# A change to a kernel

A Trainium2 kernel in raw Bass. Each change is traced through the code before it is run; then its result is given, and at the end why.

## The inputs

From the reference program:

~~~python
D_MODEL = 1024
BATCH = 1
SEQ = 512
DEPTH = 1
DEC_BATCH = 1
DEC_SEQ = 64
PAST_LEN = 512
CHUNK = 64
HEAD_DIM = 64
SWA_HEADS = 8
SWA_KV_HEADS = 2
SWA_GROUP = SWA_HEADS // SWA_KV_HEADS
WINDOW = 128
WINDOW_CHUNKS = WINDOW // CHUNK
SB_HEADS = 8
SB_BLOCK = 128
N_BUCKETS = 32
MAX_DISTANCE = 128
D_FF = 4 * D_MODEL
EPS = 1e-6
NEG_INF = -1e30
SWA_Q = SWA_HEADS * HEAD_DIM
SWA_KV = SWA_KV_HEADS * HEAD_DIM
SB_W = SB_HEADS * HEAD_DIM
D_IN = SWA_Q + 2 * SWA_KV + 3 * SB_W + 2 * D_MODEL
SPLITS = (SWA_Q, SWA_Q + SWA_KV, SWA_Q + 2 * SWA_KV, SWA_Q + 2 * SWA_KV + SB_W,
          SWA_Q + 2 * SWA_KV + 2 * SB_W, SWA_Q + 2 * SWA_KV + 3 * SB_W)
kernel_name = "streaming_swa_sink_stickbreak_hybrid_step"
_drawn_inputs = setup_inputs
def setup_inputs(seed: int = 0) -> dict:
    key = jax.random.key(seed)
    ks = jax.random.split(key, 20)
    f = jnp.float32
    def nrm(k, shape, scale):
        return jax.random.normal(k, shape, f) * scale
    swa_cache = min(WINDOW, PAST_LEN)
    return {
        "x_prompt": nrm(ks[0], (BATCH, SEQ, D_MODEL), 1.0),
        "x_sample": nrm(ks[1], (DEC_BATCH, DEC_SEQ, D_MODEL), 1.0),
        "cache_swa_k": nrm(ks[2], (DEPTH, DEC_BATCH, swa_cache, SWA_KV_HEADS, HEAD_DIM), 1.0),
        "cache_swa_v": nrm(ks[3], (DEPTH, DEC_BATCH, swa_cache, SWA_KV_HEADS, HEAD_DIM), 1.0),
        "cache_sb_k": nrm(ks[4], (DEPTH, DEC_BATCH, PAST_LEN, SB_HEADS, HEAD_DIM), 1.0),
        "cache_sb_v": nrm(ks[5], (DEPTH, DEC_BATCH, PAST_LEN, SB_HEADS, HEAD_DIM), 1.0),
        "rel_bias_table": nrm(ks[6], (N_BUCKETS, SWA_HEADS), 0.1),
        "g_norm1": 1.0 + nrm(ks[7], (DEPTH, D_MODEL), 0.05),
        "w_in": nrm(ks[8], (DEPTH, D_MODEL, D_IN), D_MODEL ** -0.5),
        "swa_sinks": nrm(ks[9], (DEPTH, SWA_HEADS), 0.5),
        "w_proj_a": nrm(ks[10], (DEPTH, SWA_Q, D_MODEL), SWA_Q ** -0.5),
        "w_proj_b": nrm(ks[11], (DEPTH, SB_W, D_MODEL), SB_W ** -0.5),
        "w_out": nrm(ks[12], (DEPTH, D_MODEL, D_MODEL), D_MODEL ** -0.5),
        "g_norm2": 1.0 + nrm(ks[13], (DEPTH, D_MODEL), 0.05),
        "w_up": nrm(ks[14], (DEPTH, D_MODEL, D_FF), D_MODEL ** -0.5),
        "w_down": nrm(ks[15], (DEPTH, D_FF, D_MODEL), D_FF ** -0.5),
        "g_final": 1.0 + nrm(ks[16], (D_MODEL,), 0.05),
    }
def setup_inputs(seed=0):
    import zlib
    import numpy as np
    out = dict(_drawn_inputs(seed))
    spreads = {}
    factors = {'cache_sb_k': 2.857, 'rel_bias_table': 8.0, 'swa_sinks': 8.0}
    for name, (base, spread) in spreads.items():
        noise = np.random.default_rng([zlib.crc32(name.encode()), seed]).standard_normal(out[name].shape)
        drawn = base * np.exp(spread * noise) if base else spread * noise
        out[name] = __import__('jax').numpy.asarray(drawn.astype(out[name].dtype))
    for name, factor in factors.items():
        out[name] = (out[name] * factor).astype(out[name].dtype)
    return out
~~~

## The kernel

This version passes the check below. Parts that the changes do not touch are left out, as marked.

~~~python
from contextlib import ExitStack
import numpy as np
import concourse.bass as bass
from concourse import mybir
F32 = mybir.dt.float32
F32R = mybir.dt.float32r
BF16 = mybir.dt.bfloat16
I32 = mybir.dt.int32
ALU = mybir.AluOpType
ACT = mybir.ActivationFunctionType
P = 128
D = 1024
KT = D // P
SEQ, NEW = 512, 64
TOK = SEQ + NEW
HALF = TOK // 2
TT = SEQ // P
PAST, WIN, CH = 512, 128, 64
HD, SBH, SWH, KVH = 64, 8, 8, 2
# ... lines 20 to 24 left out
QKV = 18
QA, KA, VA, QB, KB, VB = 0, 4, 5, 6, 10, 14
# ... lines 27 to 29 left out
SBW = 1408
# ... lines 31 to 33 left out
def build(nc, x_prompt, x_sample, cache_swa_k, cache_swa_v, cache_sb_k, cache_sb_v, rel_table, g1, w_in, sinks,
          w_pa, w_pb, w_out, g2, w_up, w_down, gf, consts, onehot, y_prompt, y_sample, p_swa_k, p_swa_v,
          p_sb_k, p_sb_v, s_swa_k, s_swa_v, s_sb_k, s_sb_v):
    with ExitStack() as ctx:
        def sem(name):
            return ctx.enter_context(nc.semaphore(name))
        base = -(-nc.sbuf_base // 64) * 64
        def at(name, shape, dt, off):
            return nc.alloc_sbuf_tensor_at(name, shape, dt, offset=base + off)
        top = [0]
        def keep(name, shape, dt=F32):
            size = int(np.prod(shape[1:])) * (2 if dt == BF16 else 4)
            t = at(name, shape, dt, top[0])
# ... lines 47 to 53 left out
        xoff = top[0]
# ... lines 55 to 74 left out
        wk = top[0]
        def work(name, shape, off, dt=F32):
            return at(name, shape, dt, wk + off)
        qkvT = work("qkvT", [P, QKV, TOK], 0)
        sp_hi = work("sp_hi", [P, SBW], 32256, F32R)
        sp_lo = work("sp_lo", [P, SBW], 37888, F32R)
        oa_hi = work("oa_hi", [P, 4, TOK], 43520, F32R)
        oa_lo = work("oa_lo", [P, 4, TOK], 43520 + 9216, F32R)
        gate = work("gate", [P, KT, TOK], 43520)
        m_a = work("m_a", [P, KT, TOK], 61952)
        ob_hi = work("ob_hi", [P, 4, TOK], 80384, F32R)
# ... lines 86 to 94 stand in the diff
        kR = work("kR", [P, TT + 1, 512], 80384)
        ckR = work("ckR", [P, 4, 512], 90624)
        bias = work("bias", [P, SWH, 2 * P], 61952)
        s_sw = work("s_sw", [P, 2, 2, 2 * P], 70144)
        pT = work("pT", [P, 2, 4, P], 74240)
        ka_st = work("ka_st", [HD, KVH, KEYS], 80384)
        vaR = work("vaR", [P, 6, P], 86016)
        kaR = work("kaR", [P, 2, P], 93440)
        ckaR = work("ckaR", [P, P], 94464)
        frow = work("frow", [SWH, RELS], 94976)
        oneh = work("oneh", [NB, RELS], 97024)
# ... lines 106 to 121 left out
        pan = ctx.enter_context(nc.psum_tensor("pan", [P, 2, 2, 512], F32))
        att = ctx.enter_context(nc.psum_tensor("att", [P, 4, 512], F32))
        x_spill = nc.dram_tensor("x_spill", [P, KT, TOK], F32, kind="Internal").ap()
        toep = nc.dram_tensor("toep", [SWH, P, RELS], F32, kind="Internal").ap()
        raw_in = [sem("raw_in0"), sem("raw_in1")]
        w_hi_ready, w_lo_ready = sem("w_hi_ready"), sem("w_lo_ready")
        tile_out = sem("tile_out")
        tile_taken = sem("tile_taken")
        x_in, xs_in = [sem("x_in0"), sem("x_in1")], sem("xs_in")
        ident_in, grow_in, const_in = sem("ident_in"), sem("grow_in"), sem("const_in")
        consts_ready = sem("consts_ready")
        gcol_out, gcol_ready = sem("gcol_out"), sem("gcol_ready")
        xT_out, xT_ready, h_hi_ready, h_ready = sem("xT_out"), sem("xT_ready"), sem("h_hi_ready"), sem("h_ready")
        ss_ready, ss_out, mean_ready, root_ready, rtok_ready = sem("ss_ready"), sem("ss_out"), sem("mean_ready"), sem("root_ready"), sem("rtok_ready")
        rrep_ready, rms_out, rms_ready = sem("rrep_ready"), sem("rms_out"), sem("rms_ready")
        spilled = sem("spilled")
        frow_out, frow_ready, toep_out, bias_in = sem("frow_out"), sem("frow_ready"), sem("toep_out"), sem("bias_in")
        ca_in = sem("ca_in")
        va_out, va_rows = sem("va_out"), sem("va_rows")
        sw_staged, sc_out, max_ready = sem("sw_staged"), sem("sc_out"), sem("max_ready")
        negm_ready, snk_ready, exp_ready, den_ready, rden_ready = sem("negm_ready"), sem("snk_ready"), sem("exp_ready"), sem("den_ready"), sem("rden_ready")
        p_ready, pT_out, pT_ready, swo_out, swo_hi, swo_taken = sem("p_ready"), sem("pT_out"), sem("pT_ready"), sem("swo_out"), sem("swo_hi"), sem("swo_taken")
        rows_out, vrows_ready, krows_ready = sem("rows_out"), sem("vrows_ready"), sem("krows_ready")
# ... lines 145 to 151 stand in the diff
        sq_ready, sq_added, h2_hi_ready, h2_ready = sem("sq_ready"), sem("sq_added"), sem("h2_hi_ready"), sem("h2_ready")
        uf_ready, u_hi_ready, u_ready = sem("uf_ready"), sem("u_hi_ready"), sem("u_ready")
        xo_out, xo_ready, gf_in, y_ready_v, y_ready_a = sem("xo_out"), sem("xo_ready"), sem("gf_in"), sem("y_ready_v"), sem("y_ready_a")
        zero_ready, newton = sem("zero_ready"), sem("newton")
        stored = sem("stored")
        def sw_cols(t):
            return slice(0, WIN + NEW) if t == TT else slice(P, 2 * P) if t == 0 else slice(0, 2 * P)
        def proj_tile(n):
            return 4 * (n // 4) + 2 * (n % 2) + (n // 2) % 2
        def halves(ap):
            return ap.rearrange("p (h t) -> p h t", h=2)
# ... lines 163 to 166 left out
        def first_panel(b):
            return b * 4 + 2
        def slot4(j):
            return (j + 2) % 4
        BANK = {"A": 0, "B": 512, "C": 1024}
        PROMPT_W = {"A": 512, "B": 512, "C": 384}
        SAMPLE_W = {"A": 512, "B": 512, "C": 256}
        PROMPT_KB = {0: (0, 0, 0, 512), 1: (2, 1024, 128, 384), 2: (1, 512, 256, 256), 3: (1, 768, 256, 256)}
        SAMPLE_KB = {0: (0, 0), 1: (0, 256), 2: (1, 512), 3: (1, 768), 4: (2, 1024)}
        PROMPT_ORDER, SAMPLE_ORDER = "BCA", "CBA"
# ... lines 177 to 179 left out
        def _(sp_):
            def load(slot, d, view, free):
                if free is not None:
                    sp_.wait_ge(w_lo_ready, free)
                for h in range(2):
                    sp_.dma_start(raw[:, slot, 4 * h:4 * h + 4, :], view(h)).then_inc(raw_in[slot], 16)
            def wide(w, c):
                v = w.rearrange("(k p) n -> p k n", p=P)
                return lambda h: v[:, 4 * h:4 * h + 4, bass.ts(c, 256)]
# ... lines 189 to 191 left out
            for part in range(2):
                cols = slice(part * D // 2, (part + 1) * D // 2)
# ... lines 194 to 205 left out
            sp_.dma_start(bias[:], bass.AP(toep.tensor, P - 1, [[RELS - 1, P], [P * RELS, SWH], [1, 2 * P]])).then_inc(bias_in, 16)
# ... lines 207 to 215 left out
            for rows, prompt, sample in ((kaR[:, 0, :], p_swa_k, None), (vaR[:, TT - 1, :], p_swa_v, None)):
                sp_.dma_start(prompt, rows).then_inc(stored, 16)
# ... lines 218 to 229 left out
            for rows, prompt, sample in ((kR, p_sb_k, s_sb_k), (vR, p_sb_v, s_sb_v)):
                sp_.dma_start(prompt.rearrange("(t p) n -> p t n", p=P), rows[:, 0:TT, :]).then_inc(stored, 16)
                sp_.dma_start(sample, rows[0:NEW, TT, :]).then_inc(stored, 16)
            with sp_.Fori(0, 3) as i:
# ... lines 234 to 239 left out
            sp_.wait_ge(sbo_taken, 10)
# ... lines 241 to 245 left out
            with sp_.Fori(0, 4) as c:
                for d in range(4):
                    load(1 - d % 2, None, (lambda h, c=c, d=d: w_up.rearrange("(k p) n -> p k n", p=P)
                                           [:, 4 * h:4 * h + 4, bass.ts(c * 4 + d, 256)]), c * 16 + 48 + 2 * d)
                for d in range(4):
                    load(1 - d % 2, None, (lambda h, c=c, d=d: w_down.rearrange("(c k p) n -> c p k n", p=P, k=KT)
                                           [bass.ds(c, 1), :, 4 * h:4 * h + 4, d * 256:(d + 1) * 256]
                                           .rearrange("c p k n -> (c p) k n")), c * 16 + 56 + 2 * d)
            for t in range(TT):
                sp_.wait_ge((y_ready_v, y_ready_a)[t % 2], t // 2 + 1)
                sp_.dma_start(y_prompt[t * P:(t + 1) * P, :], x_out[:, t, :]).then_inc(stored, 16)
            sp_.wait_ge(y_ready_v, 3)
            sp_.dma_start(y_sample, x_out[0:NEW, TT, :]).then_inc(stored, 16)
            sp_.wait_ge(stored, (6 + 4 + TT + 1) * 16)
        @block.gpsimd
        def _(pool):
            def split(slot, rs, j, ready):
                pool.wait_ge(w_hi_ready, ready)
                nc.gpsimd.tensor_tensor(w_lo[:, slot, :, :], raw[:, rs, :, j * P:(j + 1) * P],
# ... lines 265 to 279 stand in the diff
        @block.scalar
        def _(act):
            def round_w(panel, j, loads):
                act.wait_ge(raw_in[1 - j // 2], loads * 32)
                act.wait_ge(tile_out, 2 * panel - 6)
                nc.scalar.activation(w_hi[:, slot4(j), :, :], raw[:, 1 - j // 2, :, (j % 2) * P:(j % 2 + 1) * P],
                                     ACT.Copy).then_inc(w_hi_ready, 1)
            def round_at(n):
                act.wait_ge(raw_in[n // 2 % 2], (n // 4 + 1) * 32)
                act.wait_ge(tile_out, 2 * n - 6)
                nc.scalar.activation(w_hi[:, n % 4, :, :], raw[:, n // 2 % 2, :, (n % 2) * P:(n % 2 + 1) * P], ACT.Copy).then_inc(w_hi_ready, 1)
            def round_next(b, j):
                round_w(first_panel(b) + 4 + j, j, b + 2 + (j // 2))
# ... lines 293 to 311 left out
            for k in range(KT):
                act.wait_ge(xT_ready, k + 1)
                nc.scalar.activation(a_hi[:, k, :], xT[:, k, :], ACT.Copy, scale=gcol[:, k:k + 1]).then_inc(h_hi_ready, 1)
                if k in (1, 3, 5, 7):
                    squares(k // 2, (TT, 0, 1, 2)[k // 2])
                if k in (4, 6):
                    act.wait_ge(raw_in[0], 32)
                    nc.scalar.activation(w_hi[:, k // 2 - 2, :, :], raw[:, 0, :, (k // 2 - 2) * P:(k // 2 - 1) * P], ACT.Copy).then_inc(w_hi_ready, 1)
# ... lines 320 to 324 left out
            nc.scalar.activation(frow[:], pan[0:SWH, 1, 0, 0:RELS], ACT.Copy).then_inc(frow_ready, 1)
            act.wait_ge(raw_in[1], 32)
            for j in range(2):
                nc.scalar.activation(w_hi[:, 2 + j, :, :], raw[:, 1, :, j * P:(j + 1) * P], ACT.Copy).then_inc(w_hi_ready, 1)
            for n in range(4, 11):
                round_at(n)
            for i in range(2):
                for q in range(2):
                    def g(n):
                        return i * 10 + (5 * q + n)
                    def exps(n):
# ... lines 336 to 338 left out
                        for e in range(2):
                            nc.scalar.activation(s_sw[0:w, r, e, ks], s_sw[0:w, r, e, ks], ACT.Exp, bias=negm[0:w, r, e:e + 1],
                                                 accum_out=den[0:w, r, e:e + 1])
                        nc.scalar.activation(snk[0:w, r, :], snk[0:w, r, :], ACT.Exp).then_inc(exp_ready, 1)
                    def take_pT(n):
                        t, r = SW_ORDER[n], (5 * q + n) % 2
                        act.wait_ge(pT_out, g(n) + 1)
                        if t == TT:
                            for kb, kn in ((0, P), (1, NEW)):
                                last = nc.scalar.activation(pT[0:kn, r, 2 * kb:2 * kb + 2, 0:NEW],
                                                            att[0:kn, 2, kb * 256:kb * 256 + 256].rearrange("p (e n) -> p e n", e=2)[:, :, 0:NEW], ACT.Copy)
                        else:
                            lo = 256 if t == 0 else 0
                            last = nc.scalar.activation(pT[:, r, lo // P:, :].rearrange("p a n -> p (a n)"), att[:, 2, lo:], ACT.Copy)
# ... lines 353 to 368 left out
            for j in range(4):
                act.wait_ge(ckT_out, j + 1)
                nc.scalar.activation(cKT[:, j, :], att[:, 2 + j % 2, :], ACT.Copy).then_inc(ckT_ready, 1)
            round_at(21)
            for t in range(TT + 1):
                n = width(t)
                act.wait_ge(rows_out, TT + 2 + t)
                nc.scalar.activation(vR[0:n, t, :], att[0:n, t % 2, :], ACT.Copy).then_inc(vrows_ready, 1)
            def sb_logs(u, order, wid):
                for n, bank in enumerate(order):
                    cs = slice(BANK[bank], BANK[bank] + wid[bank])
                    act.wait_ge(nabs_ready, u * 3 + n + 1)
                    nc.scalar.activation(sp[:, cs], sp[:, cs], ACT.Exp).then_inc(e_ready, 1)
                    if n:
                        ln(u, n - 1, order, wid)
                ln(u, 2, order, wid)
            def ln(u, n, order, wid):
                cs = slice(BANK[order[n]], BANK[order[n]] + wid[order[n]])
                act.wait_ge(e_ready, u * 3 + n + 1)
                nc.scalar.activation(sp[:, cs], sp[:, cs], ACT.Ln, bias=1.0).then_inc(l_ready, 1)
            def sb_weights(u, order, wid):
                for n, bank in enumerate(order):
# ... lines 391 to 411 stand in the diff
                    round_next(i + 5, 2 * q)
                    if q == 0 and with_gates:
# ... lines 414 to 425 stand in the diff
                nc.scalar.activation(a_hi[:, proj_tile(n), :], mg[:, n % 2, 1, :], ACT.Copy).then_inc(m_hi_ready, 1)
                if n % 2:
                    round_next(9, n // 2)
            for n in range(KT):
                act.wait_ge(tile_taken, 2 * (first_panel(10) + n) + 2)
                nc.scalar.activation(h_hi[:, n, :], xT[:, n, :], ACT.Copy, scale=gcol[:, KT + n:KT + n + 1]).then_inc(h2_hi_ready, 1)
                act.wait_ge(sq_added, n + 1)
                nc.scalar.activation(sq[:, n % 2, :], xT[:, n, :], ACT.Square).then_inc(sq_ready, 1)
                round_next(10 + n // 4, n % 4)
            def root(n):
                act.wait_ge(mean_ready, n)
                nc.scalar.activation(rtok[:, 0:TT + 1], ss[:, 0:TT + 1], ACT.Sqrt).then_inc(root_ready, 1)
            def up_body(c, i, norm=False):
                for j in range(4):
# ... lines 440 to 443 left out
                    nc.scalar.activation(a_hi[:, i * 4 + j, :], up_f[:, j % 2, :], ACT.Copy).then_inc(u_hi_ready, 1)
# ... lines 445 to 447 left out
            with act.Fori(0, 3) as c:
                with act.Fori(0, 2) as i:
                    for j in range(4):
                        round_next(c * 4 + i + 14, j)
                with act.Fori(0, 2) as i:
                    up_body(c + 1, i)
            act.preload_act_table(ACT.Sqrt)
            for n in range(KT):
                if n < 4:
                    round_next(26, n)
                act.wait_ge(tile_taken, 2 * (first_panel(26) + n) + 2)
# ... lines 459 to 463 left out
            for t in (1, 3):
                nc.scalar.activation(x_out[:, t, :], x_out[:, t, :], ACT.Copy, scale=rtok[:, t:t + 1]).then_inc(y_ready_a, 1)
        @block.vector
        def _(dve):
# ... lines 468 to 484 left out
            def h_low(k):
                dve.wait_ge(h_hi_ready, k + 1)
                dve.wait_ge(xT_ready, k + 1)
                nc.vector.scalar_tensor_tensor(out=a_lo[:, k, :], in0=xT[:, k, :], scalar=gcol[:, k:k + 1],
                                               in1=a_hi[:, k, :].bitcast(F32), op0=ALU.mult, op1=ALU.subtract).then_inc(h_ready, 1)
# ... lines 490 to 496 left out
            def token_rms(n, spread=True):
# ... lines 498 to 506 left out
                nc.vector.scalar_tensor_tensor(out=rtok[:, cols], in0=corr[:, cols], scalar=1.5, in1=rtok[:, cols],
                                               op0=ALU.add, op1=ALU.mult).then_inc(rtok_ready, 1)
# ... lines 509 to 516 left out
            nc.vector.tensor_scalar(ss[:, 0:TT + 1], ss[:, 0:TT + 1], 1.0 / D, EPS, ALU.mult, ALU.add).then_inc(mean_ready, 1)
# ... lines 518 to 551 left out
            for i in range(2):
                for q in range(2):
                    def g(n):
                        return i * 10 + (5 * q + n)
                    def scores(n):
# ... lines 557 to 570 left out
                        nc.vector.tensor_tensor(snk[0:w, r, :], negm[0:w, r, :], ns, ALU.subtract).then_inc(snk_ready, 1)
                    def norm(n):
# ... lines 573 to 575 left out
                        nc.vector.tensor_tensor(den[0:w, r, :], den[0:w, r, :], snk[0:w, r, :], ALU.add).then_inc(den_ready, 1)
# ... lines 577 to 582 left out
                    def outputs(n):
# ... lines 584 to 589 left out
                        for e in range(2):
                            cols = oa_hi[e * HD:(e + 1) * HD, i * 2 + q, c0:c0 + w]
                            last = nc.vector.tensor_tensor(oa_lo[e * HD:(e + 1) * HD, i * 2 + q, c0:c0 + w],
                                                           att[0:HD, 3, e * P:e * P + w], cols.bitcast(F32), ALU.subtract)
# ... lines 594 to 622 left out
            def sb_sums(u, order, wid):
                for n, bank in enumerate(order):
                    w = wid[bank]
                    cs = slice(BANK[bank], BANK[bank] + w)
                    dve.wait_ge(z_out, u * 3 + (n + 1))
                    nc.vector.tensor_scalar(sp[:, cs].bitcast(I32), att[:, BANK[bank] // 512, 0:w].bitcast(I32), SIGN, None,
                                            ALU.bitwise_or).then_inc(nabs_ready, 1)
                for n, bank in enumerate(order):
                    w = wid[bank]
                    cs = slice(BANK[bank], BANK[bank] + w)
                    dve.wait_ge(l_ready, u * 3 + (n + 1))
                    nc.vector.scalar_tensor_tensor(out=sp[:, cs], in0=att[:, BANK[bank] // 512, 0:w], scalar=0.0, in1=sp[:, cs],
                                                   op0=ALU.max, op1=ALU.add).then_inc(sp_ready, 1)
                    dve.wait_ge(sp_ready, u * 3 + (n + 1))
                    nc.vector.tensor_copy(sp_hi[:, cs], sp[:, cs]).then_inc(sp_hi_ready, 1)
                    dve.wait_ge(sp_hi_ready, u * 3 + (n + 1))
                    nc.vector.tensor_tensor(sp_lo[:, cs], sp[:, cs], sp_hi[:, cs].bitcast(F32), ALU.subtract).then_inc(sp_split, 1)
            for u in range(2):
                sb_sums(u, SAMPLE_ORDER, SAMPLE_W)
                for n in range(4 * u, 4 * u + 4):
                    dve.wait_ge(tile_out, 2 * first_panel(4) + n + 1)
                    nc.vector.tensor_copy(halves(m_a[:, proj_tile(n), :]), pan_out(n % 2)).then_inc(tile_taken, 1)
                dve.wait_ge(sbo_hi, u + 1)
# ... lines 646 to 671 stand in the diff
                                        ALU.subtract).then_inc(m_ready, 1)
            dve.wait_ge(ma_gated, KT)
            dve.wait_ge(gate_ready, 2 * KT)
            for n in range(KT):
                dve.wait_ge(tile_out, 2 * first_panel(9) + n + 1)
                nc.vector.tensor_tensor(halves(mg[:, n % 2, 0, :]), pan_out(n % 2), halves(gate[:, proj_tile(n), :]), ALU.mult).then_inc(tile_taken, 1)
                dve.wait_ge(tile_taken, 2 * first_panel(9) + n + 1)
                nc.vector.tensor_tensor(mg[:, n % 2, 1, :], mg[:, n % 2, 0, :], m_a[:, proj_tile(n), :], ALU.add).then_inc(mf_ready, 1)
                if n:
                    m_low(n - 1)
            m_low(KT - 1)
            nc.vector.memset(sq_sum[:], 0.0).then_inc(sq_added, 2)
            dve.wait_ge(x_back, 16)
            for n in range(KT):
                dve.wait_ge(tile_out, 2 * (first_panel(10) + n) + 2)
                nc.vector.tensor_tensor(halves(xT[:, n, :]), pan_out(n % 2), halves(xT[:, n, :]), ALU.add).then_inc(tile_taken, 2)
                dve.wait_ge(h2_hi_ready, n + 1)
                nc.vector.scalar_tensor_tensor(out=h_lo[:, n, :], in0=xT[:, n, :], scalar=gcol[:, KT + n:KT + n + 1],
                                               in1=h_hi[:, n, :].bitcast(F32), op0=ALU.mult, op1=ALU.subtract).then_inc(h2_ready, 1)
                dve.wait_ge(sq_ready, n + 1)
                dve.wait_ge(sq_added, n + 2)
                nc.vector.tensor_tensor(sq_sum[:], sq_sum[:], sq[:, n % 2, :], ALU.add).then_inc(sq_added, 1)
            def mean(n):
                dve.wait_ge(ss_out, n)
                nc.vector.tensor_scalar(ss[:, 0:TT], att[:, 0, 0:TT], 1.0 / D, EPS, ALU.mult, ALU.add)
                nc.vector.tensor_scalar(ss[0:NEW, TT:TT + 1], att[0:NEW, 0, TT:TT + 1], 1.0 / D, EPS, ALU.mult, ALU.add).then_inc(mean_ready, 1)
            mean(1)
            token_rms(2)
            def up_body(c, i):
                for j in range(4):
                    dve.wait_ge(tile_out, 2 * (first_panel(c * 4 + i + 12) + j) + 2)
                    nc.vector.tensor_tensor(halves(up_t[:, j % 2, :]), pan_out(j % 2), halves(rms[:]), ALU.mult).then_inc(tile_taken, 2)
                    dve.wait_ge(tile_taken, 2 * (first_panel(c * 4 + i + 12) + j) + 2)
# ... lines 705 to 707 left out
                    nc.vector.tensor_tensor(a_lo[:, i * 4 + j, :], up_f[:, j % 2, :], a_hi[:, i * 4 + j, :].bitcast(F32),
                                            ALU.subtract).then_inc(u_ready, 1)
            for i in range(2):
                up_body(0, i)
            with dve.Fori(0, 3) as c:
                with dve.Fori(0, 2) as i:
                    for j in range(4):
                        dve.wait_ge(tile_out, 2 * (first_panel(c * 4 + i + 14) + j) + 2)
                        nc.vector.tensor_tensor(halves(xT[:, i * 4 + j, :]), pan_out(j % 2), halves(xT[:, i * 4 + j, :]), ALU.add).then_inc(tile_taken, 2)
                with dve.Fori(0, 2) as i:
# ... lines 718 to 727 left out
            for n in range(KT):
                dve.wait_ge(tile_out, 2 * (first_panel(26) + n) + 2)
                nc.vector.tensor_tensor(halves(xT[:, n, :]), pan_out(n % 2), halves(xT[:, n, :]), ALU.add).then_inc(tile_taken, 2)
                dve.wait_ge(sq_ready, KT + n + 1)
                dve.wait_ge(sq_added, 11 + n)
                nc.vector.tensor_tensor(sq_sum[:], sq_sum[:], sq[:, n % 2, :], ALU.add).then_inc(sq_added, 1)
# ... lines 734 to 743 left out
        def _(pe):
            def mm3(out, wh, wl, xh, xl, first, last):
                for n, (w, x) in enumerate(((wh, xh), (wh, xl), (wl, xh))):
                    for h in range(2):
                        got = nc.tensor.matmul(out[:, h, 0:HALF], w, x[:, h * HALF:(h + 1) * HALF],
                                               start=first and n == 0, stop=last and n == 2)
                return got
            def panel(number, slot, buf, hi, lo, ks=range(KT), part=(0, KT), ready=None, taken=True):
                if part[0] == 0:
                    pe.wait_ge(w_lo_ready, number + 1)
                    if taken:
                        pe.wait_ge(tile_taken, 2 * number - 2)
                for n in range(*part):
# ... lines 757 to 759 left out
                    got = mm3(pan[:, buf, :, :], w_hi[:, slot, k, :], w_lo[:, slot, k, :], hi[:, k, :], lo[:, k, :], n == 0, n == KT - 1)
                if part[1] == KT:
                    got.then_inc(tile_out, 2)
            def half_panel(number, c2, slot, hi, lo, last=None):
                if c2 == 0:
                    pe.wait_ge(w_lo_ready, number + 1)
                pe.wait_ge(tile_taken, 2 * number - 1 + c2)
                for k in range(4):
                    if last and k == 3:
                        pe.wait_ge(*last)
                    got = mm3(pan[:, c2, :, :], w_hi[:, slot, 4 * c2 + k, :], w_lo[:, slot, 4 * c2 + k, :], hi[:, k, :], lo[:, k, :], k == 0, k == 3)
                got.then_inc(tile_out, 1)
            pe.wait_ge(ident_in, 16)
            for k in range(KT):
# ... lines 774 to 777 left out
                for t in range(TT + 1):
# ... lines 779 to 781 left out
                    got = nc.tensor.transpose(att_wide(k % 2)[:, t * P:t * P + n], x_rows[0:n, t, k * P:(k + 1) * P], ident[0:n, 0:n])
                got.then_inc(xT_out, 1)
# ... lines 784 to 789 left out
            def spread_rms(n, rep):
                pe.wait_ge(rrep_ready, n)
                for t in range(TT + 1):
                    w = width(t)
                    got = nc.tensor.matmul(att_wide(0)[:, t * P:t * P + w], rep[0:w, t, :], ident[0:w, 0:w], start=True, stop=True)
                got.then_inc(rms_out, 1)
# ... lines 796 to 814 left out
            for i in range(2):
                for q in range(2):
                    def g(n):
                        return i * 10 + (5 * q + n)
                    def scores(n):
# ... lines 820 to 826 left out
                        for e in range(2):
                            got = nc.tensor.matmul(att[0:w, r, e * 256 + ks.start:e * 256 + ks.stop],
                                                   (qkvT[0:HD], qa_odd)[e][:, 2 * i + q, t * P:t * P + w], ka_st[:, i, k0:k0 + ks.stop - ks.start], start=True, stop=True)
                        got.then_inc(sc_out, 1)
                    def key_blocks(t):
                        return [(0, TT, P), (1, TT + 1, NEW)] if t == TT else [(1, 0, P)] if t == 0 else [(0, t - 1, P), (1, t, P)]
                    def transpose_p(n):
# ... lines 834 to 838 left out
                        for kb, _, kn in key_blocks(t):
                            for e in range(2):
                                c = (2 * kb + e) * P
                                got = nc.tensor.transpose(att[0:kn, 2, c:c + w], s_sw[0:w, r, e, kb * P:kb * P + kn], ident[0:w, 0:w])
                        got.then_inc(pT_out, 1)
                    def values(n):
# ... lines 845 to 849 left out
                        for m, (kb, vt, kn) in enumerate(blocks):
                            got = nc.tensor.matmul(att[0:HD, 3, 0:256].rearrange("p (e n) -> p e n", e=2)[:, :, 0:w],
                                                   vaR[0:kn, vt, i * HD:(i + 1) * HD], pT[0:kn, r, 2 * kb:2 * kb + 2, 0:w], start=m == 0, stop=m == len(blocks) - 1)
                        got.then_inc(swo_out, 1)
# ... lines 854 to 876 left out
            def rows(first, t, bank):
                n = width(t)
                for f in range(4):
                    got = nc.tensor.transpose(att[0:n, bank, f * P:(f + 1) * P], qkvT[:, first + f, t * P:t * P + n], ident[:])
                got.then_inc(rows_out, 1)
# ... lines 882 to 888 left out
            for j in range(4):
                if j >= 2:
                    pe.wait_ge(ckT_ready, j - 1)
                for k in range(4):
                    got = nc.tensor.transpose(att[:, 2 + j % 2, k * P:(k + 1) * P], ckR[:, k, j * P:(j + 1) * P], ident[:])
                got.then_inc(ckT_out, 1)
# ... lines 895 to 901 left out
            def acc(out, lhsT, rhs, start=False, stop=False):
                return nc.tensor.matmul(out, lhsT, rhs, start=start, stop=stop, skip_group_check=True)
            def sample_scores(u):
                rows = slice(u * HD, (u + 1) * HD)
                acc(att[:, 2, 0:4 * NEW], ident_b[:], smask[:], start=True)
                for h in range(4):
                    got = acc(att[0:NEW, 2, h * NEW:(h + 1) * NEW], qkvT[rows, KB + h, SEQ:TOK], qkvT[rows, QB + h, SEQ:TOK], stop=h == 3)
                got.then_inc(z_out, 1)
                for kbs in ((2, 3), (0, 1)):
                    for kb in kbs:
                        bank, c = SAMPLE_KB[kb]
                        for h in range(4):
                            got = acc(att[:, bank, c % 512 + h * NEW:c % 512 + (h + 1) * NEW], cKT[rows, h, kb * P:(kb + 1) * P],
                                      qkvT[rows, QB + h, SEQ:TOK], start=kb % 2 == 0 and h == 0, stop=kb % 2 == 1 and h == 3)
                    got.then_inc(z_out, 1)
            def tails(u, order, banks):
                for n, bank in enumerate(order):
                    pe.wait_ge(sp_split, u * 3 + (n + 1))
                    for out, terms in banks[bank]:
                        for m, (matrix, lo, c, w) in enumerate(terms):
                            for part in (sp_hi, sp_lo):
                                got = acc(out[:, lo:lo + w], matrix[:], part[:, c:c + w], stop=m == len(terms) - 1 and part is sp_lo)
                    got.then_inc(tail_out, 1)
            sample_tails = {bank: [] for bank in "ABC"}
            for kb in (4, 3, 2, 1, 0):
                bank, c = SAMPLE_KB[kb]
                sample_tails["ABC"[bank]].append((att[:, bank, c % 512:c % 512 + 256],
                                                  [(suffix if k2 == kb else neg_ones, 0, SAMPLE_KB[k2][1], 256) for k2 in range(kb, 5)]))
            prompt_tails = {bank: [] for bank in "ABC"}
            for kb in (3, 2, 1, 0):
                bank, c, q0, w = PROMPT_KB[kb]
                prompt_tails["ABC"[bank]].append((att[:, bank, c % 512:c % 512 + w],
                                                  [(suffix if k2 == kb else neg_ones, PROMPT_KB[k2][2] - q0, PROMPT_KB[k2][1], PROMPT_KB[k2][3])
                                                   for k2 in range(kb, 4)]))
            for u in range(2):
# ... lines 937 to 940 left out
                else:
                    pe.wait_ge(a_ready, 3)
                sample_scores(u)
                half_panel(18 + 2 * u, 0, slot4(2 * u), oa_hi, oa_lo)
                half_panel(18 + 2 * u, 1, slot4(2 * u), oa_hi, oa_lo)
                half_panel(19 + 2 * u, 0, slot4(2 * u + 1), oa_hi, oa_lo)
                tails(u, SAMPLE_ORDER, sample_tails)
                half_panel(19 + 2 * u, 1, slot4(2 * u + 1), oa_hi, oa_lo)
                pe.wait_ge(a_ready, 3 * u + 3)
                if u:
                    pe.wait_ge(sbo_taken, u)
                for h in range(4):
                    c = (2 * h + u) * HD
                    for kb in range(5):
                        v = vR[:, TT, c:c + HD] if kb == 4 else cV[:, kb, c:c + HD]
                        k0 = SAMPLE_KB[kb][1] + h * NEW
# ... lines 957 to 979 stand in the diff
                    panel(number, slot4(2 * q), 0, a_hi, a_lo)
# ... lines 981 to 992 stand in the diff
                half_panel(first_panel(9) + n // 2, n % 2, slot4(n // 2), ob_hi, ob_lo, last=(sbo_taken, 10) if n == 0 else None)
            pe.wait_ge(tile_taken, 2 * first_panel(10) - 1)
            for j in range(4):
                panel(first_panel(10) + j, slot4(j), j % 2, a_hi, a_lo, ks=[proj_tile(n) for n in range(KT)], ready=(m_ready, 0) if j == 0 else None)
            for j in range(4):
                panel(first_panel(11) + j, slot4(j), j % 2, a_hi, a_lo)
            def feature_sums(n):
                for t in range(TT + 1):
                    w = width(t)
                    got = nc.tensor.matmul(att[0:w, 0, t:t + 1], sq_sum[:, t * P:t * P + w], ones1[:], start=True, stop=True)
                got.then_inc(ss_out, 1)
            panel(first_panel(12), slot4(0), 0, h_hi, h_lo, ready=(h2_ready, 0))
            pe.wait_ge(sq_added, 10)
            feature_sums(1)
            panel(first_panel(12) + 1, slot4(1), 1, h_hi, h_lo)
            spread_rms(2, rrep2)
            for j in range(2, 8):
                panel(first_panel(12) + j, slot4(j % 4), j % 2, h_hi, h_lo)
            with pe.Fori(0, 3) as c:
                with pe.Fori(0, 2) as i:
                    for j in range(4):
                        panel(first_panel(c * 4 + i + 14) + j, slot4(j), j % 2, a_hi, a_lo, ready=(u_ready, c * 8) if j == 0 else None)
                with pe.Fori(0, 2) as i:
                    for j in range(4):
                        panel(first_panel(c * 4 + i + 16) + j, slot4(j), j % 2, h_hi, h_lo)
            def x_rows_out(n):
                pe.wait_ge(tile_taken, 2 * (first_panel(26) + n) + 2)
                if n >= 2:
                    pe.wait_ge(xo_ready, n - 1)
                for t in range(TT + 1):
                    w, b0 = width(t), 2 * (n % 2)
                    out = att[:, b0, t * P:(t + 1) * P] if t < TT else att[0:NEW, b0 + 1, 0:P]
                    got = nc.tensor.transpose(out, xT[:, n, t * P:t * P + w], ident[:])
                got.then_inc(xo_out, 1)
            for n in range(KT):
                panel(first_panel(26) + n, slot4(n % 4), n % 2, a_hi, a_lo, ready=(u_ready, 24) if n == 0 else None)
# ... lines 1029 to 1070 left out
~~~

## The check

Each version is built for the chip and then run in the instruction-level simulator with its race detector on. The run must end, and the outputs must be finite and agree with the reference within bounds. A version can fail by a data race, a semaphore race, a deadlock, NaN or inf, wrong values, a read of memory that it has not written, or a refusal by the build. The simulator fills memory that was never written with NaN and refuses most reads of bytes that still belong to an earlier tile.

## Change 1, to the kernel above

~~~diff
--- before.py
+++ after.py
@@ -86,9 +86,10 @@
         ob_lo = work("ob_lo", [P, 4, TOK], 80384 + 9216, F32R)
         sp = work("sp", [P, SBW], 8192)
         cV = work("cV", [P, 4, 512], 0)
-        k_st = work("k_st", [P, SEQ], 0)
-        q_st = work("q_st", [P, SEQ], 2048)
-        v_st = work("v_st", [P, TT, P], 4096)
+        k_st = [at("k_st0", [P, SEQ], F32R, xoff + 10240), at("k_st1", [P, SEQ], F32R, xoff + 12288)]
+        q_hi = [at("q_hi0", [P, SEQ], F32R, xoff + 14336), work("q_hi1", [P, SEQ], 0, F32R)]
+        q_lo = [at("q_lo0", [P, SEQ], F32R, xoff + 16384), work("q_lo1", [P, SEQ], 2048, F32R)]
+        v_st = work("v_st", [P, TT, 2, 2, HD], 4096, F32R)
         vR = at("vR", [P, TT + 1, 512], F32, xoff)
         cKT = at("cKT", [P, 4, PAST], F32, xoff + 10240)
         qa_odd = at("qa_odd", [HD, 4, TOK], F32, xoff)
@@ -145,7 +146,9 @@
         csb_in, ckT_out, ckT_ready = sem("csb_in"), sem("ckT_out"), sem("ckT_ready")
         z_out, nabs_ready, e_ready, l_ready = sem("z_out"), sem("nabs_ready"), sem("e_ready"), sem("l_ready")
         sp_ready, sp_hi_ready, sp_split, tail_out, a_ready = sem("sp_ready"), sem("sp_hi_ready"), sem("sp_split"), sem("tail_out"), sem("a_ready")
-        sbo_out, sbo_hi, sbo_taken, sb_staged, v_staged = sem("sbo_out"), sem("sbo_hi"), sem("sbo_taken"), sem("sb_staged"), sem("v_staged")
+        sbo_out, sbo_hi, sbo_taken = sem("sbo_out"), sem("sbo_hi"), sem("sbo_taken")
+        q_own_ready, kq_hi_ready, kq_ready, v_hi_ready, v_ready = sem("q_own_ready"), sem("kq_hi_ready"), sem("kq_ready"), sem("v_hi_ready"), sem("v_ready")
+        a_hi_ready, a_split, ob_low, obt_ready = sem("a_hi_ready"), sem("a_split"), sem("ob_low"), sem("obt_ready")
         gate_ready, ma_gated = sem("gate_ready"), sem("ma_gated")
         mf_ready, m_hi_ready, m_ready = sem("mf_ready"), sem("m_hi_ready"), sem("m_ready")
         x_back = sem("x_back")
@@ -265,15 +268,34 @@
                                         w_hi[:, slot, :, :].bitcast(F32), ALU.subtract).then_inc(w_lo_ready, 1)
             split(0, 0, 0, 1)
             split(1, 0, 1, 2)
-            with pool.Fori(0, 7) as b:
-                for j in range(4):
+            def split_body(b, js):
+                for j in js:
                     split(slot4(j), 1 - j // 2, j % 2, first_panel(b) + j + 1)
+            def stage_low(i, q):
+                pool.wait_ge(kq_hi_ready, i * 2 + (q + 1))
+                own, other = slice(q * HD, (q + 1) * HD), slice((1 - q) * HD, (2 - q) * HD)
+                nc.gpsimd.tensor_tensor(q_lo[q][own], qkvT[own, i + QB, 0:SEQ], q_hi[q][own].bitcast(F32), ALU.subtract).then_inc(q_own_ready, 1)
+                pool.wait_ge(q_own_ready, i * 2 + (q + 1))
+                nc.gpsimd.tensor_tensor(k_st[q][other], qkvT[own, i + KB, 0:SEQ], k_st[q][own].bitcast(F32), ALU.subtract)
+                nc.gpsimd.tensor_tensor(q_lo[q][other], qkvT[own, i + QB, 0:SEQ], q_hi[q][own].bitcast(F32), ALU.subtract).then_inc(kq_ready, 1)
+                pool.wait_ge(kq_ready, i * 2 + (q + 1))
+            with pool.Fori(0, 5) as b:
+                split_body(b, range(4))
+            split_body(5, (0, 1, 2))
+            stage_low(0, 0)
+            split_body(5, (3,))
+            stage_low(0, 1)
+            for q in range(2):
+                split_body(6, (2 * q, 2 * q + 1))
+                stage_low(1, q)
             with pool.Fori(7, 9) as b:
                 for j in range(4):
-                    split(slot4(j), 1 - j // 2, j % 2, first_panel(b) + j + 1)
+                    split_body(b, (j,))
                     pool.wait_ge(gate_ready, (b - 7) * 4 + j + 1)
                     nc.gpsimd.tensor_tensor(m_a[:, (b - 7) * 4 + j, :], m_a[:, (b - 7) * 4 + j, :],
                                             gate[:, (b - 7) * 4 + j, :], ALU.mult).then_inc(ma_gated, 1)
+                    if j % 2:
+                        stage_low(b - 5, j // 2)
             with pool.Fori(9, BODIES) as b:
                 for j in range(4):
                     split(slot4(j), 1 - j // 2, j % 2, first_panel(b) + j + 1)
@@ -391,21 +413,29 @@
                     act.wait_ge(tail_out, u * 3 + n + 1)
                     nc.scalar.activation(sp[:, BANK[bank]:BANK[bank] + wid[bank]], att[:, BANK[bank] // 512, 0:wid[bank]],
                                          ACT.Exp).then_inc(a_ready, 1)
+            def stage_high(i, q):
+                own, other = slice(q * HD, (q + 1) * HD), slice((1 - q) * HD, (2 - q) * HD)
+                nc.scalar.activation(k_st[q][own], qkvT[own, i + KB, 0:SEQ], ACT.Copy)
+                nc.scalar.activation(q_hi[q][own], qkvT[own, i + QB, 0:SEQ], ACT.Copy)
+                nc.scalar.activation(q_hi[q][other], qkvT[own, i + QB, 0:SEQ], ACT.Copy).then_inc(kq_hi_ready, 1)
             for u in range(2):
                 sb_logs(u, SAMPLE_ORDER, SAMPLE_W)
                 round_next(4, 2 * u)
+                if u:
+                    stage_high(0, 0)
                 sb_weights(u, SAMPLE_ORDER, SAMPLE_W)
                 round_next(4, 2 * u + 1)
                 act.wait_ge(sbo_out, u + 1)
                 act.wait_ge(stored, (6 + 4) * 16)
                 nc.scalar.activation(ob_hi[u * HD:(u + 1) * HD, :, SEQ:TOK], att[0:HD, 3, 0:4 * NEW].rearrange("p (h n) -> p h n", h=4),
                                      ACT.Copy).then_inc(sbo_hi, 1)
+            stage_high(0, 1)
             def sigmoids(i):
                 for j in range(4):
                     act.wait_ge(tile_taken, 2 * (first_panel(i + 5) + j) + 2)
                     gt = gate[:, (i % 2) * 4 + j, :]
                     nc.scalar.activation(gt, gt, ACT.Sigmoid).then_inc(gate_ready, 1)
-            def sb_pair(i, with_gates):
+            def sb_pair(i, with_gates=True, stage=True):
                 for q in range(2):
                     u = i * 2 + (2 + q)
                     sb_logs(u, PROMPT_ORDER, PROMPT_W)
@@ -414,12 +444,20 @@
                         sigmoids(i - 1)
                         act.preload_act_table_set("natural_log_exp_and_others")
                     sb_weights(u, PROMPT_ORDER, PROMPT_W)
+                    for bank in PROMPT_ORDER:
+                        nc.scalar.activation(sp_hi[:, BANK[bank]:BANK[bank] + PROMPT_W[bank]], att[:, BANK[bank] // 512, 0:PROMPT_W[bank]],
+                                             ACT.Exp).then_inc(a_hi_ready, 1)
                     round_next(i + 5, 2 * q + 1)
+                    if stage:
+                        stage_high(i + 1, q)
                     act.wait_ge(sbo_out, u + 1)
-                    nc.scalar.activation(ob_hi[q * HD:(q + 1) * HD, i, 0:SEQ], att[0:HD, 3, :], ACT.Copy).then_inc(sbo_hi, 1)
-            sb_pair(0, False)
-            with act.Fori(1, 4) as i:
-                sb_pair(i, True)
+                    own = slice(q * HD, (q + 1) * HD)
+                    nc.scalar.activation(ob_hi[own, i, 0:SEQ], att[0:HD, 3, :], ACT.Copy).then_inc(sbo_hi, 1)
+                    nc.scalar.activation(ob_lo[own, i, 0:SEQ], att[HD:P, 3, :], ACT.Copy).then_inc(ob_low, 1)
+            sb_pair(0, with_gates=False)
+            with act.Fori(1, 3) as i:
+                sb_pair(i)
+            sb_pair(3, stage=False)
             sigmoids(3)
             for n in range(KT):
                 act.wait_ge(mf_ready, n + 1)
@@ -646,26 +684,34 @@
                 dve.wait_ge(stored, (6 + 4) * 16)
                 nc.vector.tensor_tensor(ob_lo[u * HD:(u + 1) * HD, :, SEQ:TOK], att[0:HD, 3, 0:4 * NEW].rearrange("p (h n) -> p h n", h=4),
                                         ob_hi[u * HD:(u + 1) * HD, :, SEQ:TOK].bitcast(F32), ALU.subtract).then_inc(sbo_taken, 1)
-            def stage(i):
-                nc.vector.tensor_copy(k_st[:], qkvT[:, i + KB, 0:SEQ])
-                nc.vector.tensor_copy(q_st[:], qkvT[:, i + QB, 0:SEQ]).then_inc(sb_staged, 1)
-            stage(0)
             for part in range(2):
                 with dve.Fori(2 * part, 2 * part + 2) as i:
-                    nc.vector.tensor_copy(v_st[:], vR[:, 0:TT, bass.ts(i, P)]).then_inc(v_staged, 1)
                     if part:
                         dve.wait_ge(ma_gated, i * 4 - 4)
                     for q in range(2):
                         u = i * 2 + (2 + q)
-                        sb_sums(u, PROMPT_ORDER, PROMPT_W)
-                        if q:
-                            stage((i + 1) % 4)
-                        for j in range(2 * q, 2 * q + 2):
+                        w = i * 2 + q
+                        def take_gate(j):
                             dve.wait_ge(tile_out, 2 * (first_panel(i + 5) + j) + 2)
                             nc.vector.tensor_tensor(halves(gate[:, (i - 2 * part) * 4 + j, :]), pan_out(j % 2), halves(rms[:]), ALU.mult).then_inc(tile_taken, 2)
+                        sb_sums(u, PROMPT_ORDER, PROMPT_W)
+                        take_gate(2 * q)
+                        if q == 0:
+                            v = vR[:, 0:TT, bass.ts(i, P)].rearrange("p t (e n) -> p t e n", e=2)
+                            nc.vector.tensor_copy(v_st[:, :, :, 0, :], v).then_inc(v_hi_ready, 1)
+                            dve.wait_ge(v_hi_ready, i + 1)
+                            nc.vector.tensor_tensor(v_st[:, :, :, 1, :], v, v_st[:, :, :, 0, :].bitcast(F32), ALU.subtract).then_inc(v_ready, 1)
+                        for n, bank in enumerate(PROMPT_ORDER):
+                            cs = slice(BANK[bank], BANK[bank] + PROMPT_W[bank])
+                            dve.wait_ge(a_hi_ready, w * 3 + (n + 1))
+                            nc.vector.tensor_tensor(sp_lo[:, cs], sp[:, cs], sp_hi[:, cs].bitcast(F32), ALU.subtract).then_inc(a_split, 1)
+                        take_gate(2 * q + 1)
+                        own = slice(q * HD, (q + 1) * HD)
                         dve.wait_ge(sbo_hi, u + 1)
-                        nc.vector.tensor_tensor(ob_lo[q * HD:(q + 1) * HD, i, 0:SEQ], att[0:HD, 3, :],
-                                                ob_hi[q * HD:(q + 1) * HD, i, 0:SEQ].bitcast(F32), ALU.subtract).then_inc(sbo_taken, 1)
+                        nc.vector.tensor_tensor(sp[own, 0:SEQ], att[0:HD, 3, :], ob_hi[own, i, 0:SEQ].bitcast(F32), ALU.subtract).then_inc(obt_ready, 1)
+                        dve.wait_ge(obt_ready, w + 1)
+                        dve.wait_ge(ob_low, w + 1)
+                        nc.vector.tensor_tensor(ob_lo[own, i, 0:SEQ], sp[own, 0:SEQ], ob_lo[own, i, 0:SEQ].bitcast(F32), ALU.add).then_inc(sbo_taken, 1)
             def m_low(n):
                 dve.wait_ge(m_hi_ready, n + 1)
                 nc.vector.tensor_tensor(a_lo[:, proj_tile(n), :], mg[:, n % 2, 1, :], a_hi[:, proj_tile(n), :].bitcast(F32),
@@ -957,23 +1003,23 @@
                         got = nc.tensor.matmul(att[0:HD, 3, h * NEW:(h + 1) * NEW], v, sp[:, k0:k0 + NEW], start=kb == 0, stop=kb == 4)
                 got.then_inc(sbo_out, 1)
             def prompt_scores(q):
-                rows = slice(q * HD, (q + 1) * HD)
-                def qk(kb, out, q0, **flags):
-                    return acc(out, k_st[rows, kb * P:(kb + 1) * P], q_st[rows, q0:SEQ], **flags)
+                def qk(kb, out, q0, start=False, stop=False):
+                    acc(out, k_st[q][:, kb * P:(kb + 1) * P], q_hi[q][:, q0:SEQ], start=start)
+                    return acc(out, k_st[q][:, kb * P:(kb + 1) * P], q_lo[q][:, q0:SEQ], stop=stop)
                 strict = mask2[:, P:2 * P]
                 qk(2, att[:, 1, 0:256], 256, start=True)
                 acc(att[:, 1, 0:P], ident_b[:], strict)
                 acc(att[:, 1, 256:512], ident_b[:], mask2[:])
-                qk(3, att[:, 1, 384:512], 384, stop=True).then_inc(z_out, 1)
+                qk(3, att[:, 1, 256:512], 256, stop=True).then_inc(z_out, 1)
                 qk(1, att[:, 2, 0:384], 128, start=True)
                 acc(att[:, 2, 0:P], ident_b[:], strict, stop=True).then_inc(z_out, 1)
                 qk(0, att[:, 0, :], 0, start=True)
                 acc(att[:, 0, 0:P], ident_b[:], strict, stop=True).then_inc(z_out, 1)
             pe.wait_ge(tile_taken, 44)
             with pe.Fori(0, 4) as i:
-                pe.wait_ge(sb_staged, i + 1)
                 for q in range(2):
                     u = i * 2 + (2 + q)
+                    pe.wait_ge(kq_ready, i * 2 + (q + 1))
                     pe.wait_ge(a_ready, u * 3)
                     prompt_scores(q)
                     number = first_panel(i + 5) + 2 * q
@@ -981,12 +1027,15 @@
                     panel(number + 1, slot4(2 * q + 1), 1, a_hi, a_lo, part=(0, 4))
                     tails(u, PROMPT_ORDER, prompt_tails)
                     panel(number + 1, slot4(2 * q + 1), 1, a_hi, a_lo, part=(4, KT))
-                    pe.wait_ge(a_ready, u * 3 + 3)
                     pe.wait_ge(sbo_taken, u)
-                    pe.wait_ge(v_staged, i + 1)
-                    for kb in range(TT):
-                        c, q0 = PROMPT_KB[kb][1] + (P if kb == 3 else 0), kb * P
-                        got = acc(att[0:HD, 3, q0:SEQ], v_st[:, kb, q * HD:(q + 1) * HD], sp[:, c:c + SEQ - q0], start=kb == 0, stop=kb == TT - 1)
+                    pe.wait_ge(v_ready, i + 1)
+                    for n, kbs in enumerate(((2, 3), (1,), (0,))):
+                        pe.wait_ge(a_split, i * 6 + (3 * q + n + 1))
+                        for kb in kbs:
+                            _, c, q0, w = PROMPT_KB[kb]
+                            v = v_st[:, kb, q].rearrange("p a n -> p (a n)")
+                            acc(att[:, 3, q0:SEQ], v, sp_hi[:, c:c + w], start=kb == 2)
+                            got = acc(att[:, 3, q0:SEQ], v, sp_lo[:, c:c + w], stop=kb == 0)
                     got.then_inc(sbo_out, 1)
             pe.wait_ge(sbo_taken, 8)
             for n in range(KT):
~~~

### Trace

1. The hunks, in order.
- Buffers: `k_st[0..1]`, `q_hi[0]` and `q_lo[0]` go to `xoff` + 10240, 12288, 14336, 16384. `q_hi[1]` and `q_lo[1]` go to `wk` + 0 and 2048. `v_st` becomes [P,4,2,2,64] F32R at `wk` + 4096.
- Semaphores: `sb_staged` and `v_staged` are removed, nine are added.
- GpSimd: `stage_low` reads `qkvT`, `k_st`, `q_hi` and writes `q_lo`, `k_st[q][other]`.
- ScalarE: `stage_high` is new; three more Exp write `sp_hi`; `ob_lo` is copied from `att[HD:P,3]`.
- VectorE: `stage` is removed; `v_st` and `sp_lo` are split; `sp[own,0:SEQ]` serves as scratch.
- TensorE scores: two matmuls per block; block 3 widens to `att[:,1,256:512]`.
- TensorE values: 128 output partitions, waits on `a_split`, `v_ready`.

2. Byte ranges. Each [P,512] buffer is 2048 bytes.
- The four `xoff` buffers cover 10240 to 18432, which is `cKT` ([P,4,512] at 10240).
- `q_hi1` and `q_lo1` cover `wk` 0 to 4096. `v_st` is 4·2·2·64·4 = 4096 bytes, 4096 to 8192, and ends where `sp` starts. All three lie on `cV` (0 to 8192).
- `qkvT` tile QB = 6 starts at 6·2304 = 13824, and `sp` ends at 8192 + 5632 = 13824. KB+3 = 13 ends at 32256, where `sp_hi` starts. The staged sources stay intact.

3. Does `stage_high(0, 0)` overwrite `cKT` under a reader? `sample_scores(1)` reads `cKT`, and its last group raises `z_out` to 6. ScalarE first runs `sb_logs(1)`, whose last wait is `nabs_ready` ≥ 6, behind `dve.wait_ge(z_out, 6)`. The Trainium skill, "PSUM — Partial Sum Buffer", states that matmuls start and complete in program order, so that increment covers the earlier reads. `q_lo[0]` follows `kq_hi_ready` ≥ 1.

4. Does `stage_high(0, 1)` overwrite `cV` too early? It follows `act.wait_ge(sbo_out, 2)`, raised by the last sample value matmul. `q_lo[1]` follows `kq_hi_ready` ≥ 2. The first `v_st` write follows `sbo_hi` ≥ 2 on VectorE. All three writes come after the last read of `cV`.

5. Restaging. `stage_high(i+1, q)` follows `sb_weights(u)` with `tail_out` ≥ 3u+3; the tails come after `prompt_scores(q)` on TensorE. GpSimd's reads of `q_hi[q]` for trip i precede `kq_ready` ≥ 2i+q+1, which TensorE waits on before those scores. `v_st` of trip i follows `z_out` for u = 2i+2, issued after the value matmuls of u−1. No reader is left open.

6. Counts.
- `kq_hi_ready` gets 2 + 3·2 = 8 increments in the order (0,0), (0,1), (1,0) to (3,1). GpSimd calls `stage_low` in the same order: b = 7 gives i = 2, b = 8 gives i = 3, waits 5, 6, 7, 8.
- `a_hi_ready`, `a_split`: w = 0 waits 1 to 3, w = 3 waits 10 to 12, w = 7 waits 22 to 24; TensorE's `i*6 + 3q + n + 1` gives the same values.
- Each new semaphore has one incrementing engine.

7. Is there a cycle through GpSimd? Split of panel n needs `w_hi_ready` ≥ n+1.
- `stage_low(0,0)` follows the split of panel 24, rounded by `round_next(4,2)` just before `stage_high(0,0)`. TensorE has by then what the sample phase needs (panels 18 to 21).
- `stage_low(1,0)` follows panels 26 and 27, rounded in `sb_pair(0)`, q = 0, ahead of `stage_high(1,0)`; TensorE needs only panels 22 and 23 there.
- b = 7: panels 30 and 31 are rounded in trip 1, q = 0. `gate_ready` 1 to 4 come from `sigmoids(0)` in that same half, and `stage_high(2,0)` follows. TensorE needs `kq_ready` ≥ 5 only in trip 2.
- b = 8: `ma_gated` reaches 8 at j = 3, needing panel 37, rounded in trip 2, q = 1; VectorE wants it at i = 3.
No wait depends on a later one.

8. Bank 3 accumulation. `start=kb == 2` clears the bank's bits on all four quadrants and writes columns 256:512. Block 3 adds to 256:512, its first 128 columns masked by `mask2`. Block 1 overwrites 128:256 (bits clear) and adds elsewhere; block 0 overwrites 0:128. Every column is written. Partitions 0:64 hold the high-V part and 64:128 the low-V part, summed by `ob_hi` + `ob_lo`. The stacked K against the duplicated Q gives all four cross products, so the arithmetic matches.

9. Bank 3 readers. VectorE reads `att[0:HD,3]` after `sbo_hi`, while ScalarE may read `att[HD:P,3]`: quadrants 0–1 against 2–3. The same PSUM page reports pairs on different quadrants of one bank running clean. TensorE rewrites after `sbo_taken` ≥ u, which follows `ob_low`. Score banks 0 to 2 are read twice by ScalarE; the next `prompt_scores` waits only `kq_ready` and `a_ready` ≥ 3u, but the value matmuls ahead of it waited `a_split`, which follows `a_hi_ready`. That orders them.

10. The scratch `sp[own, 0:SEQ]`. VectorE's own read of bank A (`sp_lo` split) raised `a_split`, then TensorE raised `sbo_out`, ScalarE `sbo_hi`, so the write is ordered. The final add reads `sp` after `obt_ready`. The next `sb_sums` starts with bank B (512:1024) and reaches 0:512 third, after a `z_out` wait that TensorE raises without `sbo_taken` ≥ u+1. That is a write after a read in VectorE's own FIFO with no semaphore; it remains a possible report.

11. Are the GpSimd operands legal? In `stage_low(0,0)`, `k_st[0][other]` is partitions 64:128 while both inputs are 0:64; the `q_lo[0][other]` line does the same. The Trainium skill, "GPSIMD Engine Reference", states that core k owns partitions 16k to 16k+15 and that for `tensor_tensor` each core works on its native 16 partitions. Cores 0 to 3 would read and cores 4 to 7 would hold the output. Both inputs share a start partition, so the NCC_IBIR297 comparison is met; the output shift conflicts with the stated mapping. Whether the build refuses it, the Trainium skill does not say. The warning about Q7 cores is met by the `q_own_ready` and `kq_ready` waits.

12. Float32r buffers. ScalarE writes `ob_lo` as F32R, VectorE reads it through `bitcast(F32)` and rewrites it as F32R; every writer of a float32r matmul operand that the change adds uses the F32R name. The float32r value matmul writes columns 256:512, 128:512 and 0:512, even widths at even starts. VectorE's `sp[own]` subtract has one PSUM input and one SBUF input; the add has both SBUF inputs at `own`.

13. Weighing. Counts, aliases and bank flags close. No printed line gives a fault certain on every schedule. The open points, by order met: the partition-shifted GpSimd writes (a refusal at build, not stated as a rule), then the same-queue reuse of `sp` in step 10. The riskiest cross-engine access is `k_st[0]` written over `cKT`, closed by `act.wait_ge(nabs_ready, u * 3 + n + 1)` at value 6. The forecast is a pass, with a build refusal as the main alternative.

Verdict before the run: it passes the check (chance of passing: 57 in 100).

### Result

The version failed with a data race.

~~~text
RaceCondition: Serialization hazard (Pool instruction with Q7 core 4 reading SBUF partitions 64-79 then Pool instruction with Q7 core 0 reading SBUF partitions 64-79): the earlier instruction is Pool instruction #34 and engine Pool is only synchronized with Pool instructions through #33 when the current instruction issues; two Q7 cores both reading, or both writing, the same 16 SBUF partitions at the same time can corrupt data and hang the Pool engine (seen on trn2 hardware). Make the Pool engine wait for the earlier instruction's completion before it issues the current one.
Earlier instruction:
I-454 :  PL TensorTensor wait:S[w_hi_ready]>=26 out=[dt.float32r@w_lo_50_set+1024:[[4096, 128], [1, 1024]]] in=[dt.float32@raw_51_set+128:[[4096, 128], [256, 8], [1, 128]], dt.float32@w_hi_49_set+1024:[[4096, 128], [1, 1024]]] op=AluOpType.subtract  update:S[w_lo_ready]++1
Current instruction:
I-456 :  PL TensorTensor wait:S[kq_hi_ready]>=2 out=[dt.float32r@q_lo1_90_set+32768:[[512, 64], [1, 512]]] in=[dt.float32@qkvT_74_set+667008:[[10368, 64], [1, 512]], dt.float32@q_hi1_88_set+32768:[[512, 64], [1, 512]]] op=AluOpType.subtract  update:S[q_own_ready]++1
~~~

## Trying a fix

The earlier instruction, I-454, is the split of panel 25 (`w_hi_ready` >= 26) on 128 partitions, so Q7 core 4 reads partitions 64-79. I-456 is the first subtract of `stage_low(0, 1)`. Its operands start at partition 64, and cores count from there, so core 0 reads 64-79. Between them stands only a wait for ScalarE's `kq_hi_ready`; `q_own_ready` and `kq_ready` are waited on later. The added `own` slice for q = 1 set it off. The same gap precedes `stage_low(1, 1)`, after panel 29, and `stage_low(b - 5, 1)`, after the `m_a` multiply. A repair must wait for the last full-width instruction: `w_lo_ready` 26 and 30, and `ma_gated` in the loop. An argument of `stage_low` covers every call; a `w_lo_ready` wait alone would miss the multiply.

~~~diff
--- before.py
+++ after.py
@@ -272,5 +272,6 @@
                 for j in js:
                     split(slot4(j), 1 - j // 2, j % 2, first_panel(b) + j + 1)
-            def stage_low(i, q):
+            def stage_low(i, q, done, count):
+                pool.wait_ge(done, count)
                 pool.wait_ge(kq_hi_ready, i * 2 + (q + 1))
                 own, other = slice(q * HD, (q + 1) * HD), slice((1 - q) * HD, (2 - q) * HD)
@@ -283,10 +284,10 @@
                 split_body(b, range(4))
             split_body(5, (0, 1, 2))
-            stage_low(0, 0)
+            stage_low(0, 0, w_lo_ready, first_panel(5) + 3)
             split_body(5, (3,))
-            stage_low(0, 1)
+            stage_low(0, 1, w_lo_ready, first_panel(5) + 4)
             for q in range(2):
                 split_body(6, (2 * q, 2 * q + 1))
-                stage_low(1, q)
+                stage_low(1, q, w_lo_ready, first_panel(6) + 2 * q + 2)
             with pool.Fori(7, 9) as b:
                 for j in range(4):
@@ -296,5 +297,5 @@
                                             gate[:, (b - 7) * 4 + j, :], ALU.mult).then_inc(ma_gated, 1)
                     if j % 2:
-                        stage_low(b - 5, j // 2)
+                        stage_low(b - 5, j // 2, ma_gated, (b - 7) * 4 + j + 1)
             with pool.Fori(9, BODIES) as b:
                 for j in range(4):
~~~

Each `stage_low` now begins after the preceding full-width Pool instruction has completed: counts 25, 26, 28 and 30 of `w_lo_ready`, then 2, 4, 6 and 8 of `ma_gated`. Both semaphores are raised by Pool ahead of the wait, so no cycle arises, and later increments are ordered after it. The shifted outputs follow `q_own_ready`, and the next split follows `kq_ready`. What remains is a hidden fault in the bank 3 reads or the reuse of `sp`; a pass is likelier. Chance of passing: 73 in 100.

The patched version failed with a data race.

~~~text
RaceCondition: Single-core race (core 0)
WRITE(sp_83) without proper synchronization with prior op READ(sp_83) which is DVE instruction #412, but this WRITE is only synchronized with DVE instructions through #411.
Prior Instruction I-2410 : DVE TensorTensor out=[dt.float32r@ob_lo_82_set:R[DVE_tmp_2411][[2304, 64], [1, 512]]] in=[dt.float32@sp_83_set:[[1408, 64], [1, 512]], dt.float32@ob_lo_82_set:R[DVE_tmp_2411][[2304, 64], [1, 512]]] op=AluOpType.add  update:S[sbo_taken]++1
Current Instruction I-2426 : DVE TensorScalarPtr wait:S[z_out]>=R[DVE_tmp_2423] out=[dt.int32@sp_83_set:[[1408, 128], [1, 512]]] in=[dt.int32@att_set:[[2048, 128], [1, 512]], -2147483648] op0=AluOpType.bitwise_or reverse0=False op1=AluOpType.bypass reverse1=False apply_transpose=False is_tensor_scalar_addr=False is_scalar_tensor_tensor=False is_tensor_tensor_scan=False negate_second_output=False  update:S[nabs_ready]++1
~~~

### A second try, on top of the first

The Pool fault no longer shows; another one now does. Step 10 of the trace left it open. I-2410, VectorE instruction #412, is the q = 0 add that reads `sp[own, 0:SEQ]` and raises `sbo_taken`. I-2426 is the bank A sign write of the following `sb_sums`, over all 128 partitions of the same columns, synchronized only through #411. Its `z_out` wait proves nothing about #412: TensorE issues those scores before its next `pe.wait_ge(sbo_taken, u)`. The scratch use of `sp` added by the change set it off. The scratch write itself is ordered, through `a_split`, `sbo_out` and `sbo_hi`. A repair must supply completion of the add before the next reuse. VectorE can wait for `sbo_taken` >= u + 1 at the end of each half, since two sample increments precede the prompt ones.

~~~diff
--- before.py
+++ after.py
@@ -714,4 +714,5 @@
                         dve.wait_ge(ob_low, w + 1)
                         nc.vector.tensor_tensor(ob_lo[own, i, 0:SEQ], sp[own, 0:SEQ], ob_lo[own, i, 0:SEQ].bitcast(F32), ALU.add).then_inc(sbo_taken, 1)
+                        dve.wait_ge(sbo_taken, u + 1)
             def m_low(n):
                 dve.wait_ge(m_hi_ready, n + 1)
~~~

For u = 2 the add brings `sbo_taken` to 3, and for u = 9 to 10, so every wait is met by the instruction just issued and cannot deadlock. It orders the read before all later VectorE writes to `sp`, on both halves and across loop trips. No buffer or count changes. A fault in later trips, or in wrong values, could still be hidden; the other reuses checked are ordered, so a pass is likelier. Chance of passing: 77 in 100.

The patched version passed the check.

The run confirms both waits on this schedule; it was not run on a chip. The patch cures both faults and keeps the stacked operands. No run tested each `stage_low` wait alone: for q = 0 the added wait is more than needed, since the first subtract starts at partition 0 like the full-width ones. The `sbo_taken` wait also holds back the bank B and C work that follows; only bank A reuses those `sp` columns.

## Why change 1 failed

Two Pool instructions in which different Q7 cores both read, or both write, the same 16 partitions need a completion wait between them, even where they share no tensor; the rule comes from the message, which reports corruption and hangs seen on trn2 (not run here). The earlier splits all spanned 128 partitions. Second rule, as the race detector applies it in the second message: a VectorE write over bytes an earlier VectorE instruction reads needs that read's completion; `sp` had no such late reader before.

The trace in hindsight. Step 11 closed with "The warning about Q7 cores is met by the `q_own_ready` and `kq_ready` waits." Both waits stand after the first subtract of `stage_low`. Step 7 looked at the splits ahead of `stage_low` only for deadlock; no step asked whether the Pool instruction ahead of it had completed. Step 11 assumed the fixed core mapping, although it had noted that the shifted writes conflict with it. Its "cores 4 to 7 would hold the output" is false under the message's mapping.

Step 13's "No printed line gives a fault certain on every schedule" was false: the two Pool instructions stand in one queue, in printed lines, with no completion wait between them whatever the other engines do. Step 13 forecast a pass and ranked a build refusal first among the failures. The shifted writes to `k_st[q][other]` and `q_lo[q][other]` were built, and they stand in the patched version.

Step 10 found the second fault, the reuse of `sp`, and called it only "a possible report". The second run reported it. Step 3 calls `nabs_ready` ≥ 6 the last wait of `sb_logs(1)`, which is false: `ln` waits for `e_ready` ≥ 6 after it. The order that step 3 needs holds all the same. The counts of steps 2, 6 and 7 recount correctly.

To carry over. When a change adds a GpSimd compute instruction, count the Q7 cores from the start partition of each operand, and do the same for the Pool instructions before and after it. Where two different cores would both read, or both write, the same 16 partitions, Pool must wait for the completion of the earlier instruction before it issues the later one, even where the two share no tensor. An instruction on partitions 64 to 127 beside one on all 128 is one such pair.
